# A change to a kernel

A Trainium2 kernel in raw Bass. Each change is traced through the code before it is run; then its result is given, and at the end why.

## The inputs

From the reference program:

~~~python
D_MODEL = 2048
BATCH = 1
SEQ = 256
DEPTH = 1
DEC_BATCH = 8
DEC_SEQ = 4
PAST_LEN = 256
PAGE_SIZE = 128
GDN_HEADS = 8
GDN_DK = 128
GDN_DV = 128
GDN_CONV = 4
GDN_CHUNK = 64
GDN_QK_W = GDN_HEADS * GDN_DK
GDN_V_W = GDN_HEADS * GDN_DV
DSA_HEADS = 8
DSA_KV_HEADS = 2
DSA_HEAD_DIM = 128
IDX_HEADS = 8
IDX_DIM = 64
IDX_SCALE = IDX_HEADS ** -0.5 * IDX_DIM ** -0.5
DSA_TOPK = 256
Q_BLOCK = 128
ROPE_THETA = 500000.0
ROPE_FRACTION = 4
D_FF = 5632
FFN_CONV = 3
NORM_EPS = 1e-6
kernel_name = "hybrid_gdn_dsa_convffn_decode_step"
~~~

The reference program's inputs, by name, type and shape:

~~~text
x_prompt: float32 [1, 256, 2048]
x_sample: float32 [8, 4, 2048]
c_prompt: float32 [1, 2048]
c_sample: float32 [8, 2048]
cache_k: float32 [1, 20, 128, 2, 128]
cache_v: float32 [1, 20, 128, 2, 128]
cache_idx_k: float32 [1, 20, 128, 64]
page_table: int32 [8, 2]
state_gdn: float32 [1, 8, 8, 128, 128]
state_gdn_conv: float32 [1, 8, 3, 3072]
state_ffn_conv: float32 [1, 8, 2, 11264]
w_ada: float32 [1, 2048, 12288]
b_ada: float32 [1, 12288]
g_norm1: float32 [1, 2048]
w_in: float32 [1, 2048, 10328]
w_gdn_conv: float32 [1, 4, 3072]
a_log: float32 [1, 8]
dt_bias: float32 [1, 8]
g_gdn_norm: float32 [1, 128]
w_gdn_out: float32 [1, 1024, 2048]
w_dsa_out: float32 [1, 1024, 2048]
w_o: float32 [1, 2048, 2048]
g_norm2: float32 [1, 2048]
w_up: float32 [1, 2048, 11264]
w_ffn_conv: float32 [1, 3, 11264]
b_ffn_conv: float32 [1, 11264]
w_down: float32 [1, 5632, 2048]
g_final: float32 [2048]
~~~

## The kernel

This version passes the check below. Parts that the changes do not touch are left out, as marked.

~~~python
from contextlib import ExitStack
import numpy as np
import concourse.bass as bass
from concourse import mybir
P = 128
D_MODEL, SEQ, DB, TS = 2048, 256, 8, 4
PAGE, PAST, NPOOL = 128, 256, 20
H, DK, CONV = 8, 128, 4
QH, KV, HD = 8, 2, 128
IH, ID = 8, 64
D_FF, FCONV = 5632, 3
ROPE_THETA, EPS = 500000.0, 1e-6
NS = DB * TS
N = SEQ + NS
NC = 1 + DB
NCP = NC + NC % 2
KT = D_MODEL // P
KS, CT = 4, 2
# ... lines 19 to 21 left out
QKV_T, Z_T, DSA_T = 3 * H, H, 16
FT = D_FF // P
FC = 4
NCH = FT // FC
LV = 7
L_S = PAST + TS
# ... lines 28 to 35 left out
V_GF = V_G2 + KT
V_WC = V_GF + KT
V_WF = V_WC + CONV * QKV_T
V_BF = V_WF + FCONV * 2 * FT
V_GN = V_BF + 2 * FT
V_ALL = V_GN + 1
# ... lines 42 to 51 left out
def constants():
# ... lines 53 to 76 left out
    for n, d in enumerate((HD, ID)):
# ... lines 78 to 81 left out
        cos, sin = np.cos(ang).astype(f), np.sin(ang).astype(f)
# ... lines 83 to 96 left out
    sel = np.zeros((P, H), f)
# ... lines 98 to 107 left out
def decoder_step(nc, A, O):
    f32, f32r, i32 = mybir.dt.float32, mybir.dt.float32r, mybir.dt.int32
    ALU, ACT, AX = mybir.AluOpType, mybir.ActivationFunctionType, mybir.AxisListType
    ds = bass.ds
    ctx = ExitStack()
    with ctx:
# ... lines 114 to 117 left out
            def take(self, name, shape, dt=f32):
                size = 4 * int(np.prod(shape[1:]))
                t = nc.alloc_sbuf_tensor_at(name, shape, dt, offset=self.at)
                self.at += (size + 31) // 32 * 32
                return t
        fixed = Place(base0)
        consts = fixed.take("consts", [P, sum(CONST_SIZE.values())])
        cv, off = {}, 0
        for name, size in CONST_SIZE.items():
            cv[name] = consts[:, off:off + size]
            off += size
        ident, ones = cv["ident"], cv["ones"]
        lev = cv["lev"].rearrange("p (l i) -> p l i", l=LV)
        smask = cv["smask"].rearrange("p (m i) -> p m i", m=4)
        maskb = cv["maskb"].rearrange("p (b i) -> p b i", b=DB)
        rope = cv["rope"].rearrange("p (m n) -> p m n", m=4)
        rotm = cv["rotm"].rearrange("p (m n) -> p m n", m=2)
        causal = cv["causal"].rearrange("p (c k) -> p c k", c=2)
        causal_s, sel, eps_c, one_c = cv["causal_s"], cv["sel"], cv["eps"], cv["one"]
        vec = fixed.take("vec", [P, V_ALL])
# ... lines 138 to 162 left out
        qkv = pl.take("qkv", [P, QKV_T, N])
# ... lines 164 to 169 left out
        rows = pl.take("rows", [H, 4, N])
# ... lines 171 to 181 left out
        sq = np_.take("sq", [P, 2, N])
        ht = np_.take("ht", [P, 2, N])
        hf = np_.take("hf", [P, 2, N])
        amul = np_.take("amul", [P, KT, NC])
        c_f = np_.take("c_f", [P, KT, NCP])
# ... lines 187 to 210 stand in the diff
        r_s = gq.take("r_s", [NS, P])
        u_p = gq.take("u_p", [P, P])
        u_s = gq.take("u_s", [NS, P])
        kend = gq.take("kend", [P, 2, P])
        kend_s = gq.take("kend_s", [NS, P])
        kmask = gq.take("kmask", [NS, DB, P])
        qdec = gq.take("qdec", [P, P])
        st_p = gq.take("st_p", [P, P])
        st_in = gp.take("st_in", [P, DB, P])
        st_out = gq.take("st_out", [P, DB, P])
        o_add = gq.take("o_add", [P, NS])
        o_b = gq.take("o_b", [P, N])
        assert gp.at <= rest_at
# ... lines 224 to 281 left out
        for q_ in (pl, gq, dt_, mp, fp):
            assert q_.at <= nc.sbuf_usable_end, (q_.at, nc.sbuf_usable_end)
        bank = [ctx.enter_context(nc.psum_tensor(f"bank{i}", [P, 512], f32)) for i in range(8)]
# ... lines 285 to 295 left out
        c_ready = sem("c_ready")
        sq_ready, sq_used, ssq_ready, rs_ready = sem("sq_ready"), sem("sq_used"), sem("ssq_ready"), sem("rs_ready")
        h_t, h_hi_ready, h_lo_ready = sem("h_t"), sem("h_hi_ready"), sem("h_lo_ready")
        conv_y, conv_used = sem("conv_y"), sem("conv_used")
# ... lines 300 to 307 stand in the diff
        x_done = sem("x_done")
        sil_done, act_ready, down_done = sem("sil_done"), sem("act_ready"), sem("down_done")
        y_ready = sem("y_ready")
        used = [0] * 4
        gbase = {}
        for name, groups, sets in (("ada1", 2 * KT // CT, 2), ("qkv", QKV_T // CT, 2), ("z", Z_T // CT, 2),
                                   ("dsa", DSA_T // CT, 2), ("small", 1, 1), ("ada2", 4 * KT // CT, 1),
# ... lines 315 to 322 left out
        for first, end, size in ((0, BASE["ada2"], RAW), (BASE["ada2"], BASE["out"], RAW_A), (BASE["out"], NSLOTS, RAW)):
# ... lines 324 to 341 left out
        def split_at(name, j, i=0, per=0):
            s_ = BASE[name] + j
            return s_ % (RING_A if BASE["ada2"] <= s_ < BASE["out"] else RING), s_ + i * per
        LO_DVE = BASE["qkv"] // 2
        block = ctx.enter_context(nc.Block())
        @block.sync
        def _(sp):
            def load(r, use, slot):
                sp.wait_ge(raw_free[r], use + 1)
                sp.dma_start(raw[r].rearrange("p k c -> p (k c)"),
                             A["stream"][ds(slot, 1), :, :].rearrange("s p n -> (s p) n")).then_inc(raw_in[r], 16)
            for n, (first, end, size, before) in enumerate(stretches):
                peel = 0
                if n == 2:
                    for r in range(size):
                        if r == RAW_A:
                            sp.wait_ge(X["end"], QH)
# ... lines 359 to 361 left out
                with sp.Fori(peel, loops) as i:
                    for r in range(size):
                        load(r, i + before[r], i * size + (first + r))
                for r in range(end - first - loops * size):
                    load(r, before[r] + loops, first + loops * size + r)
# ... lines 367 to 374 stand in the diff
                pool.sem_inc(raw_free[r], 1)
            pool.sem_inc(ring_free, RING)
            pool.sem_inc(sq_used, 2)
            pool.sem_inc(h_lo_ready, 2)
            def lo(name, j, i=0, per=0):
# ... lines 380 to 382 left out
                nc.gpsimd.tensor_tensor(rest[r], raw[r], w_hi[q].bitcast(f32), ALU.subtract).then_inc(lo_ready, 1)
            def h_rest(base):
                with pool.Fori(0, KT // 2) as i:
                    for s_ in range(2):
                        pool.wait_ge(h_hi_ready, i * 2 + base + s_ + 1)
                        k = i * 2 + s_
                        nc.gpsimd.tensor_tensor(h_lo[:, ds(k, 1), :].rearrange("p k n -> p (k n)"), hf[:, s_, :],
                                                h_hi[:, ds(k, 1), :].rearrange("p k n -> p (k n)").bitcast(f32),
                                                ALU.subtract).then_inc(h_lo_ready, 1)
            def run(name, first, count, per):
                with pool.Fori(0, count // per) as i:
# ... lines 394 to 396 left out
            nc.gpsimd.tensor_tensor(cact[:, :, 1, :], c_f[:, :, :], cact[:, :, 0, :].bitcast(f32), ALU.subtract).then_inc(c_ready, 1)
            with pool.Fori(0, LO_DVE // 4) as i:
# ... lines 399 to 401 left out
            run("qkv", 0, 48 + 16 + 32, 8)
            for j in range(KT // KS):
                lo("small", j)
            run("ada2", 0, 128, 8)
# ... lines 406 to 409 left out
        def _(act):
            A_ = nc.scalar.activation
# ... lines 412 to 417 left out
            act.dma_start(vec[:, :], A["vec"]).then_inc(const_in, 16)
            act.dma_start(heads_v[:, :], A["heads_v"]).then_inc(const_in, 16)
            act.dma_start(ptab[:, :], A["ptab"]).then_inc(X["load"], 16)
            def hi(name, j, i=0, per=0):
                r, use = raw_at(name, j, i, per)
                q, cnt = split_at(name, j, i, per)
                act.wait_ge(raw_in[r], use * 16 + 16)
                act.wait_ge(ring_free, cnt + 1 + (RING - RING_A if name == "ada2" else 0))
                A_(w_hi[q], raw[r], ACT.Copy).then_inc(hi_ready, 1)
# ... lines 427 to 429 left out
            A_(cact[:, :, 0, :], c_f[:, :, :], ACT.Copy).then_inc(c_ready, 1)
            def norm_stats(n):
                with act.Fori(0, KT // 2) as i:
                    for s_ in range(2):
                        if n == 0:
                            for j in range(4):
                                hi("ada1", 4 * s_ + j, i, 8)
                        act.wait_ge(sq_used, i * 2 + n * KT + s_ + 1)
                        A_(sq[:, s_, :], x[:, ds(i * 2 + s_, 1), :].rearrange("p k n -> p (k n)"),
                           ACT.Square).then_inc(sq_ready, 1)
# ... lines 440 to 444 left out
                A_(rsb[:, :], rsb[:, :], ACT.Exp, scale=-0.5).then_inc(rs_ready, 1)
            def h_round(base):
                with act.Fori(0, KT // 2) as i:
                    for s_ in range(2):
                        act.wait_ge(h_t, i * 2 + base + s_ + 1)
                        A_(h_hi[:, ds(i * 2 + s_, 1), :].rearrange("p k n -> p (k n)"), hf[:, s_, :],
                           ACT.Copy).then_inc(h_hi_ready, 1)
# ... lines 452 to 457 left out
            def silu_tiles(g, i=0, per=0):
                for c in range(CT):
# ... lines 460 to 462 left out
                    A_(qkv[:, ds(t, 1), :].rearrange("p k n -> p (k n)"), cy[:, c, :],
                       ACT.Silu).then_inc(conv_used, 1)
            for j in range(LA):
                hi("qkv", j)
            with act.Fori(0, 5) as i:
                for j in range(4):
                    hi("qkv", LA + j, i, 8)
                silu_tiles(0, i, 2)
                for j in range(4):
                    hi("qkv", LA + 4 + j, i, 8)
                silu_tiles(1, i, 2)
            for j in range(4):
                hi("qkv", 40 + LA + j)
            silu_tiles(10)
            for j in range(4):
                hi("qkv", 44 + LA + j)
# ... lines 479 to 487 left out
            for g in range(4):
                for j in range(4):
                    hi("z", LA + 4 * g + j)
                z_tiles(g)
            with act.Fori(0, 3) as i:
                for j in range(8):
                    hi("dsa", LA + j, i, 8)
            for j in range(24 + LA, 32 + 4):
                hi("dsa", j)
            act.wait_ge(small_done, 1)
            A_(sm_t[:, 0, :], sm_a[:, :], ACT.Identity, bias=heads_v[:, 1:2])
            A_(sm_b[:, :], sm_b[:, :], ACT.Exp, scale=-1.0)
            A_(heads_v[:, 0:1], heads_v[:, 0:1], ACT.Exp)
# ... lines 501 to 503 left out
            A_(sm_a[:, :], sm_a[:, :], ACT.Exp, scale=-1.0)
            act.drain()
            A_(sm_a[:, :], sm_a[:, :], ACT.Ln, bias=one_c[0:H, :]).then_inc(row_act, 1)
            act.wait_ge(row_dve, 1)
            A_(rows[:, 2, :], rows[:, 0, :], ACT.Exp)
            A_(rows[:, 3, :], rows[:, 3, :], ACT.Exp, scale=-1.0).then_inc(row_act, 1)
            act.wait_ge(small_done, 1)
            act.dma_start(O["gdn_tail_s"].rearrange("p (t n) -> p t n", t=QKV_T), cst[:, :, HI_S + NS - HI_S:]).then_inc(out_done, 16)
            act.dma_start(O["gdn_tail_p"], cpt[:, :, :].rearrange("p t n -> p (t n)")).then_inc(out_done, 16)
            def g_load(h):
                act.dma_start(st_in[:, :, :].rearrange("p b n -> p (b n)"),
# ... lines 515 to 536 stand in the diff
                        A_(x_s[:, :], bank[4][0:NS, 2 * P:2 * P + NS], ACT.Copy)
                    A_(x_p[:, :, :].rearrange("p c n -> p (c n)"), bank[4][:, 0:2 * P], ACT.Copy).then_inc(G["xs"], 1)
                    hi("ada2", l, h, 8)
                for c in range(2):
                    act.wait_ge(G["rt"], h * 2 + c + 1)
                    if c == 0:
                        A_(r_s[:, :], bank[6][0:NS, P:2 * P], ACT.Copy)
                    A_(r_p[:, :], bank[6][:, 0:P], ACT.Copy).then_inc(G["rs"], 1)
                    act.wait_ge(G["u"], h * 2 + c + 1)
                    if c == 0:
                        A_(u_s[:, :], bank[6][0:NS, P:2 * P], ACT.Copy)
                    A_(u_p[:, :], bank[6][:, 0:P], ACT.Copy).then_inc(G["us"], 1)
                hi("ada2", 7, h, 8)
                act.wait_ge(G["o"], h + 1)
                act.dma_start(O["state_p"][ds(h, 1), :, :].rearrange("h p n -> (h p) n"), st_p[:, :]).then_inc(G["spout"], 16)
                act.dma_start(O["state_s"][ds(h, 1), :, :].rearrange("h p n -> (h p) n"),
# ... lines 553 to 564 stand in the diff
                for b in range(DB):
                    for g in range(PAST // PAGE):
                        pid = act.value_load(ptab[0:1, 2 * b + g:2 * b + g + 1], min_val=0, max_val=NPOOL - 1)
                        act.dma_start(kt_c[:, b, :, PAGE * g:PAGE * (g + 1)],
                                      A["ck"][ds(pid, 1), :, :].rearrange("s p (k n) -> (s p) k n", k=KV)).then_inc(X["load"], 16)
                        act.dma_start(ik_c[:, b, PAGE * g:PAGE * (g + 1)],
                                      A["cik"][ds(pid, 1), :, :].rearrange("s p n -> (s p) n")).then_inc(X["load"], 16)
                        act.dma_start(v_c[:, b, g, :],
                                      A["cv"][ds(pid, 1), :, :].rearrange("s p n -> (s p) n")).then_inc(X["load"], 16)
# ... lines 574 to 579 left out
            A_(vtok[:, :, :].rearrange("p c n -> p (c n)"), bank[4][:, :], ACT.Copy)
            A_(vtok_s[0:NS, :], bank[5][0:NS, 0:KV * HD], ACT.Copy)
            A_(iw_t[:, :, :].rearrange("p c n -> p (c n)"), bank[6][:, 0:2 * IH], ACT.Copy, scale=IDX_SCALE)
            A_(iw_s[:, :], bank[6][0:NS, 2 * IH:3 * IH], ACT.Copy, scale=IDX_SCALE).then_inc(X["vtd"], 1)
# ... lines 584 to 593 left out
            with act.Fori(0, QH) as h:
                hi("ada2", 8 * H, h, 8)
                hi("ada2", 8 * H + 1, h, 8)
                act.wait_ge(X["m"], h + 1)
                A_(s_p[:, 0:P], s_p[:, 0:P], ACT.Exp, bias=stat[:, 0, 0:1], scale=sc_, accum_out=stat[:, 1, 0:1])
                A_(s_p[:, P:], s_p[:, P:], ACT.Exp, bias=stat[:, 0, 1:2], scale=sc_, accum_out=stat[:, 1, 1:2])
                A_(s_s[:, :], s_s[:, :], ACT.Exp, bias=stat[0:NS, 0, 2:3], scale=sc_,
                   accum_out=stat[0:NS, 1, 2:3]).then_inc(X["p"], 1)
                hi("ada2", 8 * H + 2, h, 8)
                hi("ada2", 8 * H + 3, h, 8)
                act.wait_ge(X["pt"], h + 1)
                A_(p_t[:, :, :].rearrange("p c n -> p (c n)"), bank[5][:, 0:3 * P], ACT.Copy).then_inc(X["pts"], 1)
                for j in range(4, 8):
                    hi("ada2", 8 * H + j, h, 8)
            def gate_tiles(which, i, g0):
# ... lines 609 to 611 left out
                for c in range(CT):
                    last = A_(sg[:, which, c, :], bank[2 * bs + c][:, 0:N], ACT.Sigmoid)
                last.then_inc(g_sig, 1)
# ... lines 615 to 618 left out
            for j in range(LA):
                hi("out", j)
            def out_body(i, hold=0):
                for g0 in range(2):
                    for j in range(4):
                        hi("out", LA + 12 * g0 + j, i, 24)
                    gate_tiles(0, i, g0)
                    for j in range(4, 8):
                        hi("out", LA + 12 * g0 + j, i, 24)
# ... lines 628 to 644 left out
            def ffn_silu(c0, i):
                for c in range(CT):
                    t = i * FC + c0 + c
                    act.wait_ge(conv_y, QKV_T + i * FC + c0 + c + 1)
                    A_(fsil[:, c, :], fy[:, c, :], ACT.Silu,
                       bias=vec[:, ds(t + V_BF, 1)]).then_inc(sil_done, 1)
# ... lines 651 to 676 left out
        def _(dve):
            V = nc.vector
            T_, S_, STT, CP = V.tensor_tensor, V.tensor_scalar, V.scalar_tensor_tensor, V.tensor_copy
            row = lambda a: a.rearrange("p k n -> p (k n)")
# ... lines 681 to 683 left out
            def cond_bias(name, g, sets, i=0, per=0):
# ... lines 685 to 687 left out
                T_(ada[:, ds(t, CT), :], bank[2 * (g % sets) + 1][:, 0:CT * NCP].rearrange("p (c n) -> p c n", c=CT)[:, :, 0:NC],
                   vec[:, ds(t + V_BADA, CT)].unsqueeze(2).to_broadcast([P, CT, NC]), ALU.add).then_inc(grp_free[g % sets], 1)
# ... lines 690 to 692 left out
            def ada1_pair(first, i=0):
                for g in (first, first + 1):
                    for j in (4 * g + 1, 4 * g + 3):
# ... lines 696 to 698 left out
                        T_(rest[r], raw[r], w_hi[q].bitcast(f32), ALU.subtract).then_inc(lo_dve, 1)
# ... lines 700 to 709 left out
            def scale_shift(n, sub):
# ... lines 711 to 715 left out
                with dve.Fori(0, KT // 2) as i:
# ... lines 717 to 728 left out
                    for s_ in range(2):
                        k = i * 2 + s_
                        sh = row(ada[:, ds(k + 3 * sub * KT, 1), :])
                        T_(hf[:, s_, SEQ:].rearrange("p (t b) -> p t b", b=DB), ht[:, s_, SEQ:].rearrange("p (t b) -> p t b", b=DB),
                           sh[:, 1:NC].unsqueeze(1).to_broadcast([P, TS, DB]), ALU.add).then_inc(h_t, 1)
# ... lines 734 to 738 left out
            def conv(psum, c, src, y, st, tile, tap0, taps, hist, ntile, keep):
# ... lines 740 to 742 left out
                for w_ in range(taps):
                    wc = vec[:, ds(tile + (tap0 + w_ * ntile), 1)]
                    sp_ = src[:, c, w_:w_ + SEQ]
                    ss_ = row(st[:, ds(tile, 1), DB * w_:DB * w_ + NS])
                    if w_ == 0:
                        S_(y[:, c, 0:SEQ], sp_, wc, None, ALU.mult)
                        S_(y[:, c, SEQ:], ss_, wc, None, ALU.mult)
                        CP(row(keep[:, ds(tile, 1), :]), src[:, c, SEQ:SEQ + taps - 1])
                    else:
                        STT(y[:, c, 0:SEQ], sp_, wc, y[:, c, 0:SEQ], ALU.mult, ALU.add)
                        last = STT(y[:, c, SEQ:], ss_, wc, y[:, c, SEQ:], ALU.mult, ALU.add)
                    if w_ < taps - 1:
                        dve.drain()
                return last
            with dve.Fori(0, 6) as i:
                for g in range(2):
                    bs, _ = grp("qkv", 2, g)
                    wait_group(dve, "qkv", g, i, 2)
# ... lines 761 to 766 left out
            with dve.Fori(0, 4) as i:
                for g in range(2):
                    bs, _ = grp("dsa", 2, g)
                    wait_group(dve, "dsa", g, i, 2)
                    for c in range(CT):
                        last = CP(row(dsa[:, ds(i * 4 + 2 * g + c, 1), :]), bank[2 * bs + c][:, 0:N])
# ... lines 773 to 784 left out
            STT(sm_t[:, 1, :], sm_t[:, 0, :], 0.0, sm_a[:, :], ALU.max, ALU.add)
            S_(sm_b[:, :], sm_b[:, :], 1.0, None, ALU.add)
            dve.drain()
            V.memset(sm_t[:, 0, :], 1.0)
            S_(sm_t[:, 1, :], sm_t[:, 1, :], heads_v[:, 0:1], -1.0, ALU.mult, ALU.mult)
            V.reciprocal(rows[:, 1, :], sm_b[:, :])
            dve.drain()
            for c in range(2):
                V.tensor_tensor_scan(rows[:, 0, c * P:(c + 1) * P], sm_t[:, 0, 0:P], sm_t[:, 1, c * P:(c + 1) * P], 0.0,
                                     ALU.mult, ALU.add)
            CP(rows[:, 0, SEQ:SEQ + DB], sm_t[:, 1, SEQ:SEQ + DB])
            for t in range(1, TS):
                dve.drain()
                o_ = SEQ + t * DB
                T_(rows[:, 0, o_:o_ + DB], rows[:, 0, o_ - DB:o_], sm_t[:, 1, o_:o_ + DB], ALU.add)
            dve.drain()
            for c in range(2):
                S_(rows[:, 3, c * P:(c + 1) * P], rows[:, 0, c * P:(c + 1) * P], rows[:, 0, (c + 1) * P - 1:(c + 1) * P], None, ALU.subtract)
            T_(rows[:, 3, SEQ:].rearrange("p (t b) -> p t b", b=DB), rows[:, 0, SEQ:].rearrange("p (t b) -> p t b", b=DB),
               rows[:, 0, N - DB:N].unsqueeze(1).to_broadcast([H, TS, DB]), ALU.subtract).then_inc(row_dve, 1)
            dve.wait_ge(row_tr, 1)
            for t_, bk in ((gc_t, 2), (ke_t, 3)):
# ... lines 807 to 854 stand in the diff
                dve.drain()
                T_(tt[:, 0:2, :], at_p[:, :, :], lev[:, 0, :].unsqueeze(1).to_broadcast([P, 2, P]), ALU.mult)
                T_(tt_s[:, 0, :], at_s[:, :], smask[0:NS, 1, :], ALU.mult)
                dve.drain()
                T_(tt[:, 0:2, :], ident.unsqueeze(1).to_broadcast([P, 2, P]), tt[:, 0:2, :], ALU.subtract)
# ... lines 860 to 867 stand in the diff
                CP(tt_s[:, 1, :], bank[3][0:NS, 2 * P:2 * P + NS])
# ... lines 869 to 874 stand in the diff
                    w_ = 4 if l < LV - 1 else 2
# ... lines 876 to 890 stand in the diff
                T_(r_t[:, :], v_h[:, P:2 * P], r_t[:, :], ALU.subtract)
                dve.drain()
                T_(r_t[:, :], r_t[:, :], br[:, 1, P:2 * P], ALU.mult)
# ... lines 894 to 921 stand in the diff
                T_(rot_t[:, :], bank[2 + n % 2][:, 0:N], rope[:, 2 * kind + 1, :], ALU.mult)
                T_(t_, t_, rope[:, 2 * kind, :], ALU.mult)
                dve.drain()
                T_(t_, t_, rot_t[:, :], ALU.add)
                dve.drain()
                dve.sem_inc(X["rotd"], 1)
            dve.wait_ge(G["sin"], 16 * (H + 1))
            V.memset(vtok_s[:, :], 0.0)
            V.memset(pn_t[:, :], 0.0)
            for m in range(4):
                T_(iqm[:, m, :, :], dsa[:, 12 + m, SEQ:].unsqueeze(1).to_broadcast([P, DB, NS]), maskb, ALU.mult)
# ... lines 933 to 939 left out
            for n in range(3 * IH):
# ... lines 941 to 946 left out
                if h_ == 0:
                    S_(out_, in_, w_, None, ALU.mult)
                else:
                    STT(out_, in_, w_, out_, ALU.mult, ALU.add)
# ... lines 951 to 974 left out
            S_(sc_p[:, :, :], causal, 0.0, None, ALU.is_gt)
            S_(sc_s[:, :], causal_s[0:NS, :], 0.0, None, ALU.is_gt)
# ... lines 977 to 980 left out
            S_(bias_p[:, 0:P], wk_p[:, 0, 0:P], BIG, -BIG, ALU.mult, ALU.add)
            S_(bias_p[:, P:], wk_p[:, 1, :], BIG, -BIG, ALU.mult, ALU.add)
            S_(bias_s[:, :], wk_s[:, :], BIG, -BIG, ALU.mult, ALU.add)
            dve.drain()
            with dve.Fori(0, QH) as h:
                q_h = row(dsa[:, ds(h, 1), :])
# ... lines 987 to 1025 left out
                dve.sem_inc(X["on"], 1)
# ... lines 1027 to 1128 left out
            with dve.Fori(0, KT // 2) as i:
                for s_ in range(2):
                    k = i * 2 + s_
                    xt = row(x[:, ds(k, 1), :])
                    last = STT(xt, xt, vec[:, ds(k + V_GF, 1)], rsb[:, :], ALU.mult, ALU.mult)
# ... lines 1134 to 1136 left out
        def _(pe):
            MM = nc.tensor.matmul
            row = lambda a: a.rearrange("p k n -> p (k n)")
# ... lines 1140 to 1149 left out
            def cond(name, g, sets, s_, i=0, per=0):
                j = 4 * g + s_
                if s_ == 0:
                    n0 = g + (2 * KT // CT if name == "ada2" else 0)
                    pe.wait_ge(cond_cp, i * per + (n0 + 3 - sets))
                r, _ = raw_at(name, j, i, 4 * per)
                q, n = split_at(name, j, i, 4 * per)
                out = bank[2 * (g % sets)]
                pe.wait_ge(hi_ready, n + 1)
                for k in range(KS):
                    MM(out[0:2 * NCP, 0:CT * P], cact[:, s_ * KS + k, :, :].rearrange("p m n -> p (m n)"), w_hi[q][:, k, :],
                       start=(s_ == 0 and k == 0), stop=False)
                wait_rest(name, j, i, 4 * per)
                for k in range(KS):
                    last = MM(out[0:NCP, 0:CT * P], cact[:, s_ * KS + k, 0, :], rest[r][:, k, :],
                              start=False, stop=(s_ * KS + k == KT - 1))
                    if k == 0:
                        last.then_inc(ring_free, 1)
                last.then_inc(raw_free[r], 1)
            def turn(name, g, sets, i=0, per=0):
# ... lines 1170 to 1173 left out
                for c in range(CT):
                    last = MM(bank[2 * bs + 1][:, c * NCP:(c + 1) * NCP], cond_t[:, c * P:(c + 1) * P],
                              cv["fold"][0:2 * NCP, :], start=True, stop=True)
                last.then_inc(cond_done, 1)
            def slot(name, j, hi_of, lo_of, banks, first, last_, i=0, per=0):
# ... lines 1179 to 1181 left out
                for k in range(KS):
                    for c in range(CT):
                        w_ = w_hi[q][:, k, c * P:(c + 1) * P]
                        MM(banks[c][:, 0:N], w_, hi_of(k), start=(first and k == 0), stop=False)
                        ins = MM(banks[c][:, 0:N], w_, lo_of(k), start=False, stop=False)
                wait_rest(name, j, i, per)
                for k in range(KS):
                    for c in range(CT):
                        ins = MM(banks[c][:, 0:N], rest[r][:, k, c * P:(c + 1) * P], hi_of(k),
                                 start=False, stop=(last_ and k == KS - 1))
                        if k == 0 and c == 0:
                            ins.then_inc(ring_free, 1)
                ins.then_inc(raw_free[r], 1)
# ... lines 1195 to 1202 left out
            def norm_part(n, s_, i=0):
                pe.wait_ge(sq_ready, 2 * i + (n * KT + s_ + 1))
                MM(bank[7][:, 0:N], ones, sq[:, s_ % 2, :], start=(s_ == 0), stop=(s_ == KT - 1)).then_inc(sq_used, 1)
# ... lines 1206 to 1212 left out
            def ada1_pair(first, i=0):
                for g in (first, first + 1):
                    for s_ in range(KT // KS):
                        cond("ada1", g, 2, s_, i, 2)
# ... lines 1217 to 1220 left out
            with pe.Fori(0, KT // CT - 2) as i:
# ... lines 1222 to 1227 left out
            with pe.Fori(0, 6) as i:
                for g in range(2):
                    group("qkv", 2, g, 4 * g, 4, hh, hl, i, 2, 8)
            with pe.Fori(0, 2) as i:
                for g in range(2):
                    group("z", 2, g, 4 * g, 4, hh, hl, i, 2, 8)
            with pe.Fori(0, 4) as i:
                for g in range(2):
                    group("dsa", 2, g, 4 * g, 4, hh, hl, i, 2, 8)
            group("small", 1, 0, 0, 4, hh, hl)
            pe.wait_ge(row_act, 2)
            for m, bk in ((0, 2), (3, 3)):
                for c in range(3):
# ... lines 1241 to 1256 stand in the diff
                       qk[:, :, c * P:(c + 1) * P], start=True, stop=True)
                MM(bank[3][0:NS, 0:2 * NS].rearrange("p (m n) -> p m n", m=2), qk[:, 1, SEQ:], qk[:, :, SEQ:],
                   start=True, stop=True).then_inc(G["gram"], 1)
                for c in range(2):
                    tr(bank[7][:, c * P:(c + 1) * P], qk[:, 1, c * P:(c + 1) * P], P)
                tr(bank[7][0:NS, 2 * P:3 * P], qk[:, 1, SEQ:], P).then_inc(G["kt"], 1)
                pe.wait_ge(G["sin"], h * 16 + 16)
                pe.wait_ge(G["br"], h + 1)
                for b in range(DB):
                    v2 = lambda a: a.rearrange("p m (t b) -> p m t b", b=DB)[:, :, :, b]
                    ins = MM(v2(bank[6][:, 0:2 * NS].rearrange("p (m n) -> p m n", m=2)), st_in[:, b, :], v2(qk[:, :, SEQ:]),
                             start=True, stop=True)
                ins.then_inc(G["kss"], 1)
                pe.wait_ge(G["t1"], h + 1)
# ... lines 1271 to 1283 stand in the diff
                        turn("ada2", 0, 1, h, 2)
# ... lines 1285 to 1326 stand in the diff
                    pe.wait_ge(X["rotd"], n - 1)
                MM(bank[2 + n % 2][:, 0:N], rotm[:, kind, :], t_, start=True, stop=True).then_inc(X["rot"], 1)
            for c in range(2):
                for m in range(KV):
                    tr(bank[4][:, (c * KV + m) * P:(c * KV + m + 1) * P], dsa[:, QH + KV + m, c * P:(c + 1) * P], P)
            for m in range(KV):
                tr(bank[5][0:NS, m * P:(m + 1) * P], dsa[:, QH + KV + m, SEQ:], P)
            for c in range(3):
                w_ = P if c < 2 else NS
                ins = tr(bank[6][0:w_, c * IH:(c + 1) * IH], sm_iw[:, c * P:c * P + w_], IH)
            ins.then_inc(X["vt"], 1)
            pe.wait_ge(X["rotd"], len(turned))
            for n in range(3 * IH):
# ... lines 1340 to 1343 left out
                if n < 2 * IH:
                    c = n // IH
                    ins = MM(bank[2 + n % 2][:, 0:SEQ], dsa[pr, 12 + h_ // 2, c * P:(c + 1) * P], ikk[pr, 0:SEQ], start=True, stop=True)
                else:
                    if n == 2 * IH:
                        pe.wait_ge(X["newk"], 1)
                    for b in range(DB):
                        ins = MM(bank[2 + n % 2][0:NS, 0:L_S], iqm[pr, h_ // 2, b, :], ik_c[pr, b, :], start=(b == 0), stop=(b == DB - 1))
                ins.then_inc(X["idx"], 1)
            pe.wait_ge(X["rel"], 3 * IH)
            with pe.Fori(0, QH) as h:
                def fill(n):
                    cond("ada2", 2 * H + n // 4, 1, n % 4, h, 2)
                kv = (h >> 2).with_bounds(min_val=0, max_val=KV - 1)
                MM(bank[2][:, 0:N], rotm[:, 0, :], row(dsa[:, ds(h, 1), :]), start=True, stop=True).then_inc(X["rotq"], 1)
                pe.wait_ge(X["q"], h + 1)
                kt_h = row(dsa[:, ds(kv + QH, 1), :])
                MM(bank[3][:, 0:P], q_r[:, 0:P], kt_h[:, 0:P], start=True, stop=True)
                MM(bank[3][:, P:P + SEQ], q_r[:, P:2 * P], kt_h[:, 0:SEQ], start=True, stop=True)
                for b in range(DB):
                    ins = MM(bank[4][0:NS, 0:L_S], q_m[:, b, :], row(kt_c[:, b, ds(kv, 1), :]), start=(b == 0), stop=(b == DB - 1))
                ins.then_inc(X["s"], 1)
                fill(0)
                fill(1)
# ... lines 1368 to 1375 left out
                fill(2)
# ... lines 1377 to 1386 left out
                fill(3)
                pe.wait_ge(X["on"], h + 1)
# ... lines 1389 to 1442 left out
def kernel(**inputs):
    import concourse.bacc as bacc
    from concourse.bass_utils import run_bass_kernel_spmd
    I = {k: np.asarray(v) for k, v in inputs.items()}
# ... lines 1447 to 1507 left out
    def split(a):
        return a[:SEQ], a[SEQ:].reshape(TS, DB, -1).transpose(1, 0, 2)
# ... lines 1510 to 1513 left out
    kp, ks = split(tokens(o["k"], KV))
# ... lines 1515 to 1526 left out
~~~

## The check

Each version is built for the chip and then run in the instruction-level simulator with its race detector on. The run must end, and the outputs must be finite and agree with the reference within bounds. A version can fail by a data race, a semaphore race, a deadlock, NaN or inf, wrong values, a read of memory that it has not written, or a refusal by the build. The simulator fills memory that was never written with NaN and refuses most reads of bytes that still belong to an earlier tile.

## Change 1, to the kernel above

~~~diff
--- before.py
+++ after.py
@@ -187,24 +187,24 @@
         gp = Place(ring_at)
         gc_t = gp.take("gc_t", [P, 3, H])
         ke_t = gp.take("ke_t", [P, 3, H])
-        sqb = gp.take("sqb", [P, 2, N])
-        nrm = gp.take("nrm", [P, 2, N])
+        sqb = gp.take("sqb", [P, 3, N])
+        nrm = gp.take("nrm", [P, 3, N])
         qk = gp.take("qk", [P, 2, N])
         rows_m = gp.take("rows_m", [H, 3, N])
         br = gp.take("br", [P, 3, N])
-        e_p = gp.take("e_p", [P, 2, P])
         e_s = gp.take("e_s", [NS, NS])
-        qkd_p = gp.take("qkd_p", [P, 2, P])
         qkd_s = gp.take("qkd_s", [NS, NS])
         at_s = gp.take("at_s", [NS, NS])
         bt_s = gp.take("bt_s", [NS, NS])
         tt = gp.take("tt", [P, 4, P])
         tt_s = gp.take("tt_s", [NS, 2, NS])
-        x_p = gp.take("x_p", [P, 2, P])
         x_s = gp.take("x_s", [NS, NS])
         gq = Place(tail_at)
         at_p = gq.take("at_p", [P, 2, P])
-        bt_p = gq.take("bt_p", [P, LV - 1, 2, P])
+        e_p = gq.take("e_p", [P, 2, P])
+        qkd_p = gq.take("qkd_p", [P, 2, P])
+        x_p = gq.take("x_p", [P, 2, P])
+        bt_p = gq.take("bt_p", [P, 2, 2, P])
         r_t = gq.take("r_t", [P, P])
         r_ts = gq.take("r_ts", [P, NS])
         r_p = gq.take("r_p", [P, P])
@@ -300,8 +300,8 @@
         small_done = sem("small_done")
         row_dve, row_act, row_tr = sem("row_dve"), sem("row_act"), sem("row_tr")
         G = {n: sem("gdn_" + n) for n in (
-            "sq ssq rowm bc nrm br qk gram kt e d t1 t1t x xs dt t kss ra rt rs u us kend qkd sa S1 ks rb sb o osq "
-            "oss on sin spout ssout dve act").split()}
+            "sq ssq rowm bc nrm br qk gram kt e d t1 t1t x xs dt t kss ra rt rs u us kend qkd sa S1 ks ssm rb sb o "
+            "sin spout ssout dve").split()}
         X = {n: sem("dsa_" + n) for n in (
             "load rot rotd vt vtd iqm idx rel acc newk topk q rotq s m p pn pt ptm pts o on ot end outd ikn").split()}
         g_sig, mix_done = sem("g_sig"), sem("mix_done")
@@ -367,8 +367,8 @@
             sp.wait_ge(y_ready, KT // 2)
             sp.dma_start(O["y"], x[:, :, :].rearrange("p k n -> p (k n)")).then_inc(out_done, 16)
             sp.wait_ge(out_done, 16 * 8)
-            sp.wait_ge(G["spout"], 16 * H)
-            sp.wait_ge(G["ssout"], 16 * H)
+            sp.wait_ge(G["spout"], 16 * (H + 1))
+            sp.wait_ge(G["ssout"], 16 * (H + 1))
         @block.gpsimd
         def _(pool):
             for r in range(RAW):
@@ -515,22 +515,28 @@
                               A["state"][ds(h, 1), :, :].rearrange("h p n -> (h p) n")).then_inc(G["sin"], 16)
             g_load(0)
             act.wait_ge(out_done, 32)
-            with act.Fori(0, H) as h:
-                A_(sqb[:, 0, :], qkv[:, ds(h, 1), :].rearrange("p k n -> p (k n)"), ACT.Square)
-                A_(sqb[:, 1, :], qkv[:, ds(h + H, 1), :].rearrange("p k n -> p (k n)"), ACT.Square).then_inc(G["sq"], 1)
-                hi("ada2", 0, h, 8)
-                act.wait_ge(G["ssq"], h + 1)
+            def squares(hr):
+                A_(sqb[:, 0, :], qkv[:, ds(hr, 1), :].rearrange("p k n -> p (k n)"), ACT.Square)
+                A_(sqb[:, 1, :], qkv[:, ds(hr + H, 1), :].rearrange("p k n -> p (k n)"), ACT.Square).then_inc(G["sq"], 1)
+            def norms(n, m):
+                act.wait_ge(G["ssq"], n)
                 A_(nrm[:, 0, :], bank[2][:, 0:N], ACT.Ln, bias=eps_c)
                 A_(nrm[:, 1, :], bank[3][:, 0:N], ACT.Ln, bias=eps_c)
+                if m == 3:
+                    A_(nrm[:, 2, :], bank[7][:, 0:N], ACT.Ln, bias=eps_c, scale=1.0 / DK)
                 act.drain()
-                A_(nrm[:, :, :], nrm[:, :, :], ACT.Exp, scale=-0.5).then_inc(G["nrm"], 1)
-                act.wait_ge(G["bc"], h + 1)
-                for m in range(3):
-                    last = A_(br[:, m, :], bank[4 + m][:, 0:N], ACT.Copy)
+                A_(nrm[:, 0:m, :], nrm[:, 0:m, :], ACT.Exp, scale=-0.5).then_inc(G["nrm"], 1)
+                act.wait_ge(G["bc"], n)
+                for c in range(3):
+                    last = A_(br[:, c, :], bank[4 + c][:, 0:N], ACT.Copy)
                 last.then_inc(G["br"], 1)
+            squares(0)
+            norms(1, 2)
+            with act.Fori(0, H) as h:
                 act.wait_ge(G["e"], h + 1)
                 A_(e_s[:, :], e_s[:, :], ACT.Exp)
                 A_(e_p[:, :, :], e_p[:, :, :], ACT.Exp).then_inc(G["d"], 1)
+                hi("ada2", 0, h, 8)
                 for l in range(1, LV):
                     act.wait_ge(G["x"], h * (LV - 1) + l)
                     if l == 1:
@@ -553,12 +559,10 @@
                               st_out[:, :, :].rearrange("p b n -> p (b n)")).then_inc(G["ssout"], 16)
                 hn = (h + 1) & (H - 1)
                 g_load(hn)
-                A_(sqb[:, 0, :], o_b[:, :], ACT.Square).then_inc(G["osq"], 1)
-                act.wait_ge(G["oss"], h + 1)
-                A_(nrm[:, 0, :], bank[7][:, 0:N], ACT.Ln, bias=eps_c, scale=1.0 / DK)
-                act.drain()
-                A_(nrm[:, 0, :], nrm[:, 0, :], ACT.Exp, scale=-0.5).then_inc(G["on"], 1)
-                act.wait_ge(G["dve"], h + 1)
+                A_(sqb[:, 2, :], o_b[:, :], ACT.Square)
+                squares(hn)
+                norms(h + 2, 3)
+            act.wait_ge(G["dve"], 1)
             act.wait_ge(G["sin"], 16 * (H + 1))
             with ExitStack() as rs_:
                 act.wait_ge(X["load"], 16)
@@ -807,48 +811,36 @@
                 CP(t_[:, 0:2, :].rearrange("p c h -> p (c h)"), bank[bk][:, 0:2 * H])
                 CP(t_[0:NS, 2, :], bank[bk][0:NS, 2 * H:3 * H])
             dve.drain()
+            def head_rows(hr):
+                S_(rows_m[:, :, :], rows[:, 0:3, :], sel[0:H, ds(hr, 1)], None, ALU.mult).then_inc(G["rowm"], 1)
+            def head_qk(hr, n):
+                dve.wait_ge(G["nrm"], n)
+                STT(qk[:, 0, :], row(qkv[:, ds(hr, 1), :]), DK ** -0.5, nrm[:, 0, :], ALU.mult, ALU.mult)
+                T_(qk[:, 1, :], row(qkv[:, ds(hr + H, 1), :]), nrm[:, 1, :], ALU.mult).then_inc(G["qk"], 1)
+            dve.sem_inc(G["spout"], 16)
+            dve.sem_inc(G["ssout"], 16)
+            head_rows(0)
+            head_qk(0, 1)
             with dve.Fori(0, H) as h:
-                q_h, k_h, v_h = (row(qkv[:, ds(h + m * H, 1), :]) for m in range(3))
-                S_(rows_m[:, :, :], rows[:, 0:3, :], sel[0:H, ds(h, 1)], None, ALU.mult).then_inc(G["rowm"], 1)
-                dve.wait_ge(G["nrm"], h + 1)
-                STT(qk[:, 0, :], q_h, DK ** -0.5, nrm[:, 0, :], ALU.mult, ALU.mult)
-                T_(qk[:, 1, :], k_h, nrm[:, 1, :], ALU.mult).then_inc(G["qk"], 1)
+                v_h = row(qkv[:, ds(h + 2 * H, 1), :])
+                def level_mask(l):
+                    T_(bt_p[:, l % 2, :, :], at_p[:, :, :], lev[:, l, :].unsqueeze(1).to_broadcast([P, 2, P]), ALU.mult)
                 dve.wait_ge(G["br"], h + 1)
                 for c in range(2):
                     S_(e_p[:, c, :], br[:, 0, c * P:(c + 1) * P], gc_t[:, c, ds(h, 1)], 0.0, ALU.subtract, ALU.min)
                 S_(e_s[:, :], br[0:NS, 0, SEQ:], gc_t[0:NS, 2, ds(h, 1)], 0.0, ALU.subtract, ALU.min)
-                T_(r_t[:, :], v_h[:, 0:P], br[:, 1, 0:P], ALU.mult)
                 dve.drain()
                 dve.sem_inc(G["e"], 1)
-                T_(qdec[:, :], qk[:, 0, P:2 * P], br[:, 2, P:2 * P], ALU.mult)
-                dve.wait_ge(G["kss"], h + 1)
-                T_(o_add[:, :], bank[6][:, 0:NS], br[:, 2, SEQ:], ALU.mult)
-                T_(r_ts[:, :], bank[6][:, NS:2 * NS], br[:, 2, SEQ:], ALU.mult)
-                dve.drain()
-                T_(r_ts[:, :], v_h[:, SEQ:], r_ts[:, :], ALU.subtract)
-                dve.drain()
-                T_(r_ts[:, :], r_ts[:, :], br[:, 1, SEQ:], ALU.mult)
-                dve.drain()
-                dve.sem_inc(G["ra"], 1)
-                dve.wait_ge(G["kt"], h + 1)
-                for c in range(2):
-                    S_(kend[:, c, :], bank[7][:, c * P:(c + 1) * P], ke_t[:, c, ds(h, 1)], None, ALU.mult)
-                S_(kend_s[:, :], bank[7][0:NS, 2 * P:3 * P], ke_t[0:NS, 2, ds(h, 1)], None, ALU.mult)
-                dve.drain()
-                T_(kmask[:, :, :], kend_s[:, :].unsqueeze(1).to_broadcast([NS, DB, P]),
-                   cv["bcol"][0:NS, :].unsqueeze(2).to_broadcast([NS, DB, P]), ALU.mult)
-                dve.drain()
-                dve.sem_inc(G["kend"], 1)
                 dve.wait_ge(G["d"], h + 1)
                 T_(e_p[:, :, :], e_p[:, :, :], cv["incl"].unsqueeze(1).to_broadcast([P, 2, P]), ALU.mult)
                 T_(e_s[:, :], e_s[:, :], smask[0:NS, 0, :], ALU.mult)
                 dve.drain()
                 dve.wait_ge(G["gram"], h + 1)
                 g_p = bank[2][:, :].rearrange("p (c m n) -> p c m n", c=2, m=2)
+                T_(at_p[:, :, :], g_p[:, :, 1, :], e_p[:, :, :], ALU.mult)
+                T_(at_s[:, :], bank[3][0:NS, NS:2 * NS], e_s[:, :], ALU.mult)
                 T_(qkd_p[:, :, :], g_p[:, :, 0, :], e_p[:, :, :], ALU.mult)
-                T_(at_p[:, :, :], g_p[:, :, 1, :], e_p[:, :, :], ALU.mult)
                 T_(qkd_s[:, :], bank[3][0:NS, 0:NS], e_s[:, :], ALU.mult)
-                T_(at_s[:, :], bank[3][0:NS, NS:2 * NS], e_s[:, :], ALU.mult)
                 dve.drain()
                 T_(at_p[:, :, :], at_p[:, :, :], br[:, 1, 0:SEQ].rearrange("p (c n) -> p c n", c=2), ALU.mult)
                 T_(at_s[:, :], at_s[:, :], br[0:NS, 1, SEQ:], ALU.mult)
@@ -860,8 +852,7 @@
                 T_(tt_s[:, 0, :], ident[0:NS, 0:NS], tt_s[:, 0, :], ALU.subtract)
                 dve.drain()
                 dve.sem_inc(G["t1"], 1)
-                for c in range(2):
-                    T_(bt_p[:, :, c, :], at_p[:, c, :].unsqueeze(1).to_broadcast([P, LV - 1, P]), lev[:, 1:LV, :], ALU.mult)
+                level_mask(1)
                 T_(bt_s[:, :], at_s[:, :], smask[0:NS, 2, :], ALU.mult)
                 dve.wait_ge(G["t1t"], h + 1)
                 CP(tt[:, 2:4, :].rearrange("p c n -> p (c n)"), bank[3][:, 0:2 * P])
@@ -869,6 +860,29 @@
                 dve.drain()
                 dve.sem_inc(G["t"], 1)
                 for l in range(1, LV):
+                    if l < LV - 1:
+                        level_mask(l + 1)
+                    if l == 1:
+                        dve.wait_ge(G["kss"], h + 1)
+                        T_(o_add[:, :], bank[6][:, 0:NS], br[:, 2, SEQ:], ALU.mult)
+                        T_(r_ts[:, :], bank[6][:, NS:2 * NS], br[:, 2, SEQ:], ALU.mult)
+                        T_(r_t[:, :], v_h[:, 0:P], br[:, 1, 0:P], ALU.mult)
+                        dve.drain()
+                        T_(r_ts[:, :], v_h[:, SEQ:], r_ts[:, :], ALU.subtract)
+                    if l == 2:
+                        T_(r_ts[:, :], r_ts[:, :], br[:, 1, SEQ:], ALU.mult)
+                        T_(qdec[:, :], qk[:, 0, P:2 * P], br[:, 2, P:2 * P], ALU.mult)
+                        dve.wait_ge(G["kt"], h + 1)
+                        for c in range(2):
+                            S_(kend[:, c, :], bank[7][:, c * P:(c + 1) * P], ke_t[:, c, ds(h, 1)], None, ALU.mult)
+                        S_(kend_s[:, :], bank[7][0:NS, 2 * P:3 * P], ke_t[0:NS, 2, ds(h, 1)], None, ALU.mult)
+                    if l == 3:
+                        T_(kmask[:, :, :], kend_s[:, :].unsqueeze(1).to_broadcast([NS, DB, P]),
+                           cv["bcol"][0:NS, :].unsqueeze(2).to_broadcast([NS, DB, P]), ALU.mult)
+                    if l == 4:
+                        dve.sem_inc(G["kend"], 1)
+                        dve.wait_ge(G["ssout"], h * 16 + 16)
+                        T_(st_out[:, :, :], st_in[:, :, :], br[:, 2, N - DB:N].unsqueeze(2).to_broadcast([P, DB, P]), ALU.mult)
                     if l == 5:
                         cond_copy("ada2", 0, 1, h, 2)
                     dve.wait_ge(G["dt"], h * (LV - 1) + l)
@@ -876,15 +890,15 @@
                     tv = tt[:, 0:w_, :].rearrange("p c n -> p (c n)")
                     T_(tv, tv, bank[5][:, 0:w_ * P], ALU.subtract)
                     if l == 1:
-                        T_(tt_s[:, 0, :], tt_s[:, 0, :], bank[6][0:NS, 0:NS], ALU.subtract)
+                        T_(tt_s[:, 0, :], tt_s[:, 0, :], bank[3][0:NS, 0:NS], ALU.subtract)
                     dve.drain()
                     dve.sem_inc(G["t"], 1)
                 cond_bias("ada2", 0, 1, h, 2)
+                dve.wait_ge(G["spout"], h * 16 + 16)
                 dve.wait_ge(G["sa"], h + 1)
                 CP(st_p[:, :], bank[3][:, 0:P])
                 dve.drain()
                 dve.sem_inc(G["S1"], 1)
-                T_(st_out[:, :, :], st_in[:, :, :], br[:, 2, N - DB:N].unsqueeze(2).to_broadcast([P, DB, P]), ALU.mult)
                 dve.wait_ge(G["ks"], h + 1)
                 T_(r_t[:, :], bank[4][:, 0:P], br[:, 2, P:2 * P], ALU.mult)
                 dve.drain()
@@ -894,28 +908,31 @@
                 dve.drain()
                 dve.sem_inc(G["rb"], 1)
                 for m, bk in enumerate((5, 7)):
+                    dve.wait_ge(G["ssm"], h * 2 + m + 1)
                     so = st_out[:, 4 * m:4 * m + 4, :].rearrange("p b n -> p (b n)")
                     T_(so, so, bank[bk][:, :], ALU.add)
                 dve.wait_ge(G["sb"], h + 1)
-                STT(st_p[:, :], st_p[:, :], br[:, 2, SEQ - 1:SEQ], bank[3][:, 0:P], ALU.mult, ALU.add)
                 CP(o_b[:, 0:SEQ], bank[2][:, 0:SEQ])
                 T_(o_b[:, SEQ:], bank[2][:, SEQ:N], o_add[:, :], ALU.add)
+                STT(st_p[:, :], st_p[:, :], br[:, 2, SEQ - 1:SEQ], bank[3][:, 0:P], ALU.mult, ALU.add)
                 dve.drain()
                 dve.sem_inc(G["o"], 1)
+                hn = (h + 1) & (H - 1)
+                head_rows(hn)
                 cond_copy("ada2", 1, 1, h, 2)
-                dve.wait_ge(G["on"], h + 1)
-                STT(o_b[:, :], o_b[:, :], vec[:, V_GN:V_GN + 1], nrm[:, 0, :], ALU.mult, ALU.mult)
+                head_qk(hn, h + 2)
+                STT(o_b[:, :], o_b[:, :], vec[:, V_GN:V_GN + 1], nrm[:, 2, :], ALU.mult, ALU.mult)
                 dve.drain()
                 T_(o_b[:, :], o_b[:, :], row(z[:, ds(h, 1), :]), ALU.mult)
                 dve.drain()
                 CP(row(og_hi[:, ds(h, 1), :]), o_b[:, :])
                 dve.drain()
                 T_(row(og_lo[:, ds(h, 1), :]), o_b[:, :], row(og_hi[:, ds(h, 1), :]).bitcast(f32), ALU.subtract)
-                dve.drain()
                 cond_bias("ada2", 1, 1, h, 2)
-                dve.wait_ge(G["spout"], h * 16 + 16)
-                dve.wait_ge(G["ssout"], h * 16 + 16)
-                dve.sem_inc(G["dve"], 1)
+            dve.drain()
+            dve.wait_ge(G["spout"], H * 16 + 16)
+            dve.wait_ge(G["ssout"], H * 16 + 16)
+            dve.sem_inc(G["dve"], 1)
             turned = [(dsa[:, QH + m, :], 0) for m in range(KV)] + [(dsa[:, 12 + m, :], 1) for m in range(4)] + [(ikk[:, :], 1)]
             for n, (t_, kind) in enumerate(turned):
                 dve.wait_ge(X["rot"], n + 1)
@@ -1241,16 +1258,20 @@
                     w_ = P if c < 2 else NS
                     ins = tr(bank[bk][0:w_, c * H:(c + 1) * H], rows[:, m, c * P:c * P + w_], H)
             ins.then_inc(row_tr, 1)
-            with pe.Fori(0, H) as h:
-                def fill(n):
-                    cond("ada2", n // 4, 1, n % 4, h, 2)
-                pe.wait_ge(G["rowm"], h + 1)
-                pe.wait_ge(G["sq"], h + 1)
+            def head_sums(n, last_o):
+                pe.wait_ge(G["rowm"], n)
+                pe.wait_ge(G["sq"], n)
+                if last_o:
+                    MM(bank[7][:, 0:N], ones, sqb[:, 2, :], start=True, stop=True)
                 MM(bank[2][:, 0:N], ones, sqb[:, 0, :], start=True, stop=True)
                 MM(bank[3][:, 0:N], ones, sqb[:, 1, :], start=True, stop=True).then_inc(G["ssq"], 1)
                 for m in range(3):
                     ins = MM(bank[4 + m][:, 0:N], ones[0:H, :], rows_m[:, m, :], start=True, stop=True)
                 ins.then_inc(G["bc"], 1)
+            head_sums(1, False)
+            with pe.Fori(0, H) as h:
+                def fill(n):
+                    cond("ada2", n // 4, 1, n % 4, h, 2)
                 pe.wait_ge(G["qk"], h + 1)
                 for c in range(2):
                     MM(bank[2][:, c * 2 * P:(c + 1) * 2 * P].rearrange("p (m n) -> p m n", m=2), qk[:, 1, c * P:(c + 1) * P],
@@ -1271,13 +1292,12 @@
                 for c in range(2):
                     tr(bank[3][:, c * P:(c + 1) * P], tt[:, c, :], P)
                 tr(bank[3][0:NS, 2 * P:2 * P + NS], tt_s[:, 0, :], NS).then_inc(G["t1t"], 1)
-                pe.wait_ge(G["ra"], h + 1)
                 for l in range(1, LV):
                     pe.wait_ge(G["t"], h * LV + l)
                     for c in range(2):
                         if l == 1 and c == 1:
                             MM(bank[4][0:NS, 2 * P:2 * P + NS], bt_s[:, :], tt_s[:, 1, :], start=True, stop=True)
-                        ins = MM(bank[4][:, c * P:(c + 1) * P], bt_p[:, l - 1, c, :], tt[:, 2 + c, :], start=True, stop=True)
+                        ins = MM(bank[4][:, c * P:(c + 1) * P], bt_p[:, l % 2, c, :], tt[:, 2 + c, :], start=True, stop=True)
                     ins.then_inc(G["x"], 1)
                     fill(l - 1)
                     if l == LV - 1:
@@ -1285,42 +1305,45 @@
                     pe.wait_ge(G["xs"], h * (LV - 1) + l)
                     for c in range(2):
                         if l == 1 and c == 1:
-                            MM(bank[6][0:NS, 0:NS], x_s[:, :], tt_s[:, 0, :], start=True, stop=True)
+                            MM(bank[3][0:NS, 0:NS], x_s[:, :], tt_s[:, 0, :], start=True, stop=True)
                         ins = MM(bank[5][:, c * P:(c + 1) * P], x_p[:, c, :], tt[:, c, :], start=True, stop=True)
                     if l < LV - 1:
                         for c in range(2):
                             ins = MM(bank[5][:, (2 + c) * P:(3 + c) * P], tt[:, c, :], x_p[:, c, :], start=True, stop=True)
                     ins.then_inc(G["dt"], 1)
                 pe.wait_ge(G["t"], h * LV + LV)
+                pe.wait_ge(G["kend"], h + 1)
                 tr(bank[6][0:NS, P:2 * P], r_ts[:, :], P)
                 tr(bank[6][:, 0:P], r_t[:, :], P).then_inc(G["rt"], 1)
                 pe.wait_ge(G["rs"], h * 2 + 1)
                 MM(bank[6][:, 0:P], tt[:, 0, :], r_p[:, :], start=True, stop=True)
                 MM(bank[6][0:NS, P:2 * P], tt_s[:, 0, :], r_s[:, :], start=True, stop=True).then_inc(G["u"], 1)
-                pe.wait_ge(G["kend"], h + 1)
                 pe.wait_ge(G["us"], h * 2 + 1)
-                MM(bank[3][:, 0:P], kend[:, 0, :], u_p[:, :], start=True, stop=True)
+                MM(bank[3][:, 0:P], kend[:, 0, :], u_p[:, :], start=True, stop=True).then_inc(G["sa"], 1)
                 MM(bank[2][:, 0:P], u_p[:, :], qkd_p[:, 0, :], start=True, stop=True)
                 MM(bank[2][:, SEQ:N], u_s[:, :], qkd_s[:, :], start=True, stop=True)
-                for b in range(DB):
-                    ins = MM(bank[5 if b < 4 else 7][:, (b % 4) * P:(b % 4 + 1) * P], kmask[:, b, :], u_s[:, :], start=True, stop=True)
-                ins.then_inc(G["sa"], 1)
                 fill(6)
                 pe.wait_ge(G["S1"], h + 1)
                 MM(bank[4][:, 0:P], st_p[:, :], qk[:, 1, P:2 * P], start=True, stop=True).then_inc(G["ks"], 1)
+                def sample_states(m):
+                    for b in range(4):
+                        ins = MM(bank[(5, 7)[m]][:, b * P:(b + 1) * P], kmask[:, 4 * m + b, :], u_s[:, :], start=True, stop=True)
+                    ins.then_inc(G["ssm"], 1)
+                sample_states(0)
                 pe.wait_ge(G["rb"], h + 1)
                 tr(bank[6][:, 0:P], r_t[:, :], P).then_inc(G["rt"], 1)
+                sample_states(1)
                 pe.wait_ge(G["rs"], h * 2 + 2)
                 MM(bank[6][:, 0:P], tt[:, 1, :], r_p[:, :], start=True, stop=True).then_inc(G["u"], 1)
+                MM(bank[2][:, P:2 * P], st_p[:, :], qdec[:, :], start=True, stop=False)
                 pe.wait_ge(G["us"], h * 2 + 2)
-                MM(bank[2][:, P:2 * P], st_p[:, :], qdec[:, :], start=True, stop=False)
-                MM(bank[2][:, P:2 * P], u_p[:, :], qkd_p[:, 1, :], start=False, stop=True)
-                MM(bank[3][:, 0:P], kend[:, 1, :], u_p[:, :], start=True, stop=True).then_inc(G["sb"], 1)
+                MM(bank[3][:, 0:P], kend[:, 1, :], u_p[:, :], start=True, stop=True)
+                MM(bank[2][:, P:2 * P], u_p[:, :], qkd_p[:, 1, :], start=False, stop=True).then_inc(G["sb"], 1)
                 fill(7)
-                pe.wait_ge(G["osq"], h + 1)
-                MM(bank[7][:, 0:N], ones, sqb[:, 0, :], start=True, stop=True).then_inc(G["oss"], 1)
+                head_sums(h + 2, True)
                 turn("ada2", 1, 1, h, 2)
-                pe.wait_ge(G["dve"], h + 1)
+            pe.wait_ge(G["dve"], 1)
+            pe.wait_ge(G["br"], H + 1)
             turned = [(dsa[:, QH + m, :], 0) for m in range(KV)] + [(dsa[:, 12 + m, :], 1) for m in range(4)] + [(ikk[:, :], 1)]
             for n, (t_, kind) in enumerate(turned):
                 if n >= 2:
~~~

### Trace

1. The diff, in its order.
   - Layout: `sqb` and `nrm` grow to three planes. `e_p`, `qkd_p`, `x_p` move from `gp` to `gq`. `bt_p` shrinks from six levels to two.
   - Semaphores: `osq oss on act` go, `ssm` comes. Sync waits 16*(H+1) on `spout` and `ssout`.
   - ACT: `squares` and `norms` are peeled for head 0 and repeated at the end of each trip. The `dve` wait leaves the loop.
   - DVE: `head_rows` and `head_qk` are peeled. Side work moves between levels. `spout`/`ssout` get an initial 16. A drain goes.
   - PE: `head_sums` is peeled, the `ra` wait goes, the sample product moves from bank 6 to bank 3, sample states split over `ssm`, and `dve` is waited for once together with `br` H+1.

2. Space. `gp` gains 2*288*4 = 2304 bytes and loses three times 1024, net -768. `gq` gains 3072 and drops `bt_p` from 6144 to 2048, net -1024. Both shrink.

3. Does the two-slot `bt_p` get overwritten early? `level_mask(1)` fills slot 1 before the first `t`. At l=1 level 2 goes to slot 0. At l=2 level 3 goes to slot 1, which PE read for level 1. DVE has then passed `dt` for l=1, and that matmul follows the `x` matmuls. The Trainium skill's TensorE page states that matmuls complete in program order. At l=5 level 6 fills slot 0, last read at level 4, and `dt` 4 has passed. Each new mask is drained before the `t` increment that PE needs. At l=6 nothing is written.

4. Is bank 6 left unguarded without `ra`? The level 1 sample product now goes to `bank[3][0:NS, 0:NS]`. DVE copied bank 3 out before its first `t`, and PE passed that `t`. DVE reads the product after `dt`, which is on a later matmul. Bank 6 is next written by `tr(bank[6][0:NS, P:2 * P]...)`, after `kend` h+1, raised at l=4, behind DVE's bank 6 reads at l=1. Bank 7 is read at l=2 and rewritten by `sample_states(1)`, also behind `kend`.

5. Spread DVE chain. `r_ts` is multiplied at l=1, drained, subtracted, drained at the level's end, then scaled at l=2. `kend_s` is written at l=2 and drained; `kmask` reads it at l=3 and is drained; `kend` rises at l=4. Each read after a write has a drain.

6. Can `spout` or `ssout` be met by the wrong increment? DVE adds 16 before the loop. Head 0 waits 16, met by that alone, because the first store is issued after `o` 1, which DVE raises later. Head 1 waits 32, head 7 waits 128, the end waits 144 = 16*9. Each store is awaited before the next can be issued, so every count is complete. `st_out` is written at l=4 behind `ssout`, `st_p` behind `spout`. `st_in` is read behind `kss`, itself behind `sin`, and is reloaded only after `o`.

7. Split sums. `sa` is on the bank 3 matmul, and DVE copies bank 3 only. The second bank 3 write follows `S1`. Bank 5 and bank 7 reads wait for `ssm` 2h+1 and 2h+2. The bank 2 group over P:2P opens, a bank 3 matmul intervenes, then the group closes; no other start touches bank 2, so its written bits survive. `sb` is on the last of them, so both banks have landed. `u_p` is replaced only after `u` 2h+2, behind its first readers.

8. Head pipeline, h=0. After `o` 1, ACT squares `o_b` and both planes of head 1 (`sq`=2). DVE raises `rowm`=2, and PE runs `head_sums(2, True)` into banks 7, 2, 3, 4, 5, 6. Their old readers on DVE precede `o`. ACT's bank 6 copies precede `us`, which PE waited for. ACT then writes `nrm` (2) and `br` (2). DVE's last `br` read precedes `o`; its earlier `nrm` reads precede it too. `head_qk(1, 2)` overwrites `qk` after `nrm` 2, hence after every PE reader. `o_b` is changed in place after the same wait, so its square is finished. Middle trip h=4: `hn` = 5, counts 6. Last trip h=7: `hn` = 0, counts 9, so `br` ends at H+1.

9. Next trip. Gram writes banks 2 and 3 after `qk`, behind ACT's reads through `nrm`. The bank 7 transposes are behind the same wait. Bank 6 state products wait for `br`; banks 4 and 5 follow `t`, which follows DVE's `br` wait. `e_p` is masked after `d` as before.

10. Deadlock question: DVE now does `cond_copy("ada2", 1...)` before `nrm`. It needs fills 4 to 7; PE does `fill(7)` before `head_sums`, and ACT issued `hi` 7 before waiting for `o`. `fill(7)` needs nothing later from DVE. `rowm` rises before the copy. `hi` 0 now follows `d`; PE first needs it in `fill(0)`, after `x` 1. No cycle appears.

11. Exit. PE waits for `dve` 1 and `br` 9, so banks 4 to 6 are clear of ACT's last copies before they are rewritten. DVE's first new work waits for `rot` from PE, and inherits that. Sync's final counts of 144 match nine sixteens. The removed drain after `og_lo` is replaced by the one after the loop.

12. ACT at exit: its last three copies write `br`, then it waits for `dve` 1 and `sin` 144 and starts cache loads into `kt_c`, `ik_c`, `v_c`. DVE's `dve` increment waits for `nrm` 9 but not for `br` 9, so no printed wait holds those loads behind the copies. Would the bytes meet? `br` lies at about 12864 to 16320 from `ring_at`. The placement of the caches is in left-out lines, so no overlap is shown. `sqb` and `rows_m` are safe anyway, because ACT passed `bc` 9.

13. Weighing. The level ring, bank reuse, preloaded counts and head prefetch all close with printed waits. The riskiest new access is `head_qk(hn, h + 2)` overwriting `qk` inside the previous head, closed by `dve.wait_ge(G["nrm"], n)`, which stands behind PE's `ssq`. The exit loads against the last `br` copies remain the one possible data race, dependent on unprinted placement. The forecast is a pass, with that reservation.

Verdict before the run: it passes the check (chance of passing: 68 in 100).

### Result

The version failed with a data race.

~~~text
RaceCondition: Single-core race (core 0)
WRITE(v_c_120) without proper synchronization with prior op WRITE(br_92) which is Activation instruction #544, but this WRITE is only synchronized with Activation instructions through #543. The current op is SDMA packets on HWDGE queue of Activation (qActDynamicHW) engines 0,1,2,3,4,5,6,7,8,9,10,11,12,13,14,15 (#72 on engine 0).
Prior Instruction I-1279 : ACT Activation wait:S[gdn_bc]>=R[Activation_tmp_1270] out=[dt.float32@br_92_set:[[864, 128], [1, 288]]] in=[dt.float32@bank4_set:[[512, 128], [1, 288]], 0, 1, 0] func=ActivationFunctionType.Copy 
Current Instruction I-1546 : ACT DMACopy out=[dt.float32@v_c_120_set+3072:[[4096, 128], [1, 256]], R64[Activation_bcreg0_lo:Activation_bcreg0_hi]] in=[dt.float32@in_cv_set:R[Activation_tmp_1538][[256, 128], [1, 256]], R64[Activation_bcreg0_lo:Activation_bcreg0_hi]] queue=qActDynamicHW mode=Copy oob_is_err=True cce_op=AluOpType.bypass single_packet=False ant_dge_precooked=True  update:S[dsa_load]+=16
~~~

## Trying a fix

Step 12 found this: `WRITE(v_c_120)` is the ACT-issued `v_c` load, and `WRITE(br_92)`, Activation #544, is a `br` copy from `bank4` in the last `norms(h + 2, 3)`, while synchronization reaches only #543. ACT must wait for `br` H + 1 before the loads.

~~~diff
--- before.py
+++ after.py
@@ -564,4 +564,5 @@
                 norms(h + 2, 3)
             act.wait_ge(G["dve"], 1)
+            act.wait_ge(G["br"], H + 1)
             act.wait_ge(G["sin"], 16 * (H + 1))
             with ExitStack() as rs_:
~~~

`br` rises once for head 0 and once per trip, so nine is its final count, raised on the third copy, behind the two earlier ones. The copies need only `bc` 9, which ACT already passed, so no deadlock follows. DVE's and PE's other accesses in the area stand behind `dve` 1. The layout does not change. The remaining risk is a second exit overlap in left-out lines, hidden so far by this stop. Chance of passing: 86 in 100.

The patched version passed the check.

The run confirms that ACT's wait for `br` 9 orders the last copies before the cache loads; the patched version was not run on a chip. The patch cures the fault and gives up only the overlap of those loads with the copies. That PE's last `rows_m` reads stand behind `dve` 1 is likely at most: it rests on the left-out body of `turn` and `cond_bias`. The printed order is `bc` 9, then `br` 9. The try's ground against a deadlock is better put through PE: it raises `bc` 9 before it waits for `dve` 1, so the copies and `br` 9 need nothing that the new wait holds back.

## Why change 1 failed

The rule comes from the Trainium skill's PSUM page: the sequencer waits only for earlier instructions to be dispatched, so a place behind the copies in ACT's queue proves nothing.

In the passing kernel DVE waited for `br` h+1 before raising `dve`, and ACT waited for `dve` h+1 in each trip. On a chip a late copy could overwrite loaded cache values; whether the timing ever allows it is not run.

The trace in hindsight. Step 12 had the missing order but set it aside because no overlap was shown, and step 13 forecast a pass. Printed lines pointed to reuse. ACT waits for `act.wait_ge(G["sin"], 16 * (H + 1))` before the cache loads, which makes sense if they land on the head loop's buffers, `st_in` being in `gp` beside `br`. The change also gives PE `pe.wait_ge(G["br"], H + 1)` and gives neither ACT nor DVE such a wait.

Step 12 also called `sqb` and `rows_m` safe because ACT had passed `bc` 9. The message shows that wait attached to the very copy that the load is not ordered after. For `sqb` printed waits give the order: PE's reads precede `ssq` 9, which precedes `nrm` 9, and DVE waits for that before `dve` 1. For `rows_m` an order through PE's later `turn` into `cond_bias` is likely. The trace's byte figures, 12864 to 16320, recount correctly. Steps 6 and 8 stand: the preloaded counts and the in-loop prefetch are unchanged in the patched version.

To carry over. When a loop is pipelined so that its last trip does the next trip's work, check that whatever reuses the memory of that extra work is ordered after its last accesses, here after `br` 9 and not only `nrm` 9. A DMA issued by the same engine needs that order too.
